# A change to a kernel

A Trainium2 kernel in Tile. Each change is traced through the code before it is run; then its result is given, and at the end why.

## The inputs

From the reference program:

~~~python
D_MODEL = 1024
BATCH = 1
SEQ = 2048
DEPTH = 1
N_MIXERS = 2
NORM_EPS = 1e-6
GLA_HEADS = 4
GLA_DK = D_MODEL // 2
GLA_DV = D_MODEL
GLA_DK_HEAD = GLA_DK // GLA_HEADS
GLA_DV_HEAD = GLA_DV // GLA_HEADS
GLA_RANK = 16
GLA_TAU = 16.0
GLA_CHUNK = 64
GLA_IN = 2 * GLA_DK + GLA_DV + GLA_RANK + GLA_DV
DSW_HEADS = 16
DSW_HEAD_DIM = D_MODEL // DSW_HEADS
DSW_WIDTH = DSW_HEADS * DSW_HEAD_DIM
DSW_GROUPS = ((128, 1), (512, 4), (2048, 16))
N_GROUPS = len(DSW_GROUPS)
DSW_IN = N_GROUPS * 3 * DSW_WIDTH + DSW_WIDTH
REL_BUCKETS = 32
REL_MAX_DIST = 2048
D_MIX = D_MODEL
M_HEADS = 4
M_DH = 96
M_W = M_HEADS * M_DH
M_CHUNK = 64
M_CONV = 4
A_HEADS = 6
A_KV = 2
A_DH = 64
A_W = A_HEADS * A_DH
A_KVW = A_KV * A_DH
WINDOW = 128
S_HEADS = 4
S_DH = 64
S_W = S_HEADS * S_DH
S_BLOCK = 128
EPS = 1e-6
SPLITS = (M_W, M_W, M_HEADS, M_HEADS, M_W,
          A_W, A_KVW, A_KVW, A_W,
          S_W, S_W, S_W, S_W)
N_IN = int(sum(SPLITS))
_drawn_inputs = setup_inputs
def setup_inputs(seed=0):
    out = dict(first_inputs(seed))
    for name, value in second_inputs(seed + 1).items():
        if name != "x":
            out[name + "_2"] = value
    return out
def setup_inputs(seed=0):
    import zlib
    import numpy as np
    out = dict(_drawn_inputs(seed))
    spreads = {}
    factors = {'g_post_2': 4.102,
     'm_conv_b_2': 6.072,
     'm_b_i_2': 64.0,
     'm_b_f_2': 24.224,
     'm_norm_g_2': 5.266,
     'm_skip_2': 8.0,
     'a_sinks_2': 25.303}
    for name, (base, spread) in spreads.items():
        noise = np.random.default_rng([zlib.crc32(name.encode()), seed]).standard_normal(out[name].shape)
        drawn = base * np.exp(spread * noise) if base else spread * noise
        out[name] = __import__('jax').numpy.asarray(drawn.astype(out[name].dtype))
    for name, factor in factors.items():
        out[name] = (out[name] * factor).astype(out[name].dtype)
    return out
~~~

## The kernel

This version passes the check below. Parts that the changes do not touch are left out, as marked.

~~~python
from contextlib import ExitStack
import numpy as np
import concourse.bass as bass
import concourse.tile as tile
from concourse import mybir
F32 = mybir.dt.float32
F32R = mybir.dt.float32r
BF16 = mybir.dt.bfloat16
U8 = mybir.dt.uint8
AF = mybir.ActivationFunctionType
OP = mybir.AluOpType
AX = mybir.AxisListType
PSUM = bass.MemoryType.PSUM
DRAM = bass.MemoryType.DRAM
S = 2048
D = 1024
T = 256
NT = S // T
NK = D // 128
EPS = 1e-6
class K:
    def __init__(self, tc, I, O, ctx):
        self.tc, self.nc, self.I, self.O, self.ctx = tc, tc.nc, I, O, ctx
        nc = self.nc
        P = self.pool
# ... lines 26 to 29 left out
        dram = lambda n, s: self.dp.tile(s, F32, name=n)
# ... lines 31 to 38 left out
        io = cp.tile([128, 128], F32, name="io")
        nc.gpsimd.iota(io, pattern=[[1, 128]], base=0, channel_multiplier=-1,
                       allow_small_or_imprecise_dtypes=True)
        self.io = io
        self.ident = cp.tile([128, 128], F32, name="ident")
        nc.vector.tensor_scalar(self.ident, io, 0.0, None, op0=OP.is_equal)
        self.ones = cp.tile([128, 128], F32, name="ones")
        nc.vector.memset(self.ones, 1.0)
        self.epsc = cp.tile([128, 1], F32, name="epsc")
# ... lines 48 to 51 left out
    def pool(self, name, bufs, space=None):
        kw = {} if space is None else dict(space=space)
        if space is not DRAM:
            kw["reuse_waits"] = "tile"
        return self.ctx.enter_context(self.tc.tile_pool(name=name, bufs=bufs, **kw))
    def phase(self, ctx, name, halves=4, hf=1, **banks):
        tp = lambda n, **kw: ctx.enter_context(self.tc.tile_pool(name=n, reuse_waits="tile", **kw))
        self.banks = banks
        self.pp = tp("ps_" + name, bufs=1, space=PSUM)
        self.wp = tp("w_" + name, bufs=1)
        self.hp = tp("h_" + name, bufs=halves)
        self.hf = hf
        return tp("sb_" + name, bufs=2)
    def behind(self, ins, before):
        self.tc.add_manual_dep(ins, before.name, mybir.DependencyInfo(mybir.DependencyClass.NoSync,
                                                                      mybir.DependencyReason.DATA), reason="table")
    def table(self, name):
        self.tab = self.nc.scalar.preload_act_table_set(name).ins
        for i in self.acts:
            self.behind(self.tab, i)
        self.acts = []
    def act(self, out, src, func, **kw):
        i = self.nc.scalar.activation(out, src, func, **kw).ins
        self.behind(i, self.tab)
        self.acts.append(i)
    def ps(self, tag, shape):
        return self.pp.tile(shape, F32, name=tag, tag=tag, bufs=self.banks[tag])
    def split(self, hi, lo, src):
        nc = self.nc
        nc.gpsimd.tensor_scalar(hi, src, 1.0, 0.0, op0=OP.mult, op1=OP.add)
        nc.vector.tensor_tensor(lo, src, hi.bitcast(F32), op=OP.subtract)
    def weights(self, src, name, n=256):
        nc = self.nc
        hi = self.wp.tile([128, NK, n], F32R, name=name + "h")
        lo = self.wp.tile([128, NK, n], F32R, name=name + "l")
        for j in range(0, NK, 2):
            st = self.sp.tile([128, 2, n], F32, name="stage", tag="stage")
            nc.sync.dma_start(st, src[:, j:j + 2, :])
            self.split(hi[:, j:j + 2, :], lo[:, j:j + 2, :], st)
        return [hi[:, k, :] for k in range(NK)], [lo[:, k, :] for k in range(NK)]
    def load_h(self, src):
        h = self.hp.tile([128, NK, T], F32, name="hf", tag="hf", bufs=self.hf)
        self.nc.sync.dma_start(h, src)
        return self.split_h(h)
    def split_h(self, h):
        his, los = [], []
        for j in range(0, NK, 4):
            hi = self.hp.tile([128, 4, T], F32R, name="hh", tag="hh")
            lo = self.hp.tile([128, 4, T], F32R, name="hl", tag="hl")
            self.split(hi, lo, h[:, j:j + 4, :])
            his += [hi[:, i, :] for i in range(4)]
            los += [lo[:, i, :] for i in range(4)]
        return his, los
    def dense3(self, out, a, ca, b, cb):
        mm = self.nc.tensor.matmul
        (ah, al), (bh, bl) = a, b
        for k in range(NK):
            mm(out, ah[k][:, ca], bh[k][:, cb], start=(k == 0), stop=False)
            mm(out, ah[k][:, ca], bl[k][:, cb], start=False, stop=False)
            mm(out, al[k][:, ca], bh[k][:, cb], start=False, stop=(k == NK - 1))
    def rstd(self, out, ss, n):
        nc = self.nc
        self.act(out, ss, AF.Ln, bias=self.epsc, scale=1.0 / n)
        self.act(out, out, AF.Exp, scale=-0.5)
    def silu_col(self, src, n, name):
        nc = self.nc
        e = self.cp.tile([128, n], F32, name=name)
        self.act(e, src, AF.Exp, scale=-1.0)
        self.act(e, e, AF.Ln, bias=self.onec)
        self.act(e, e, AF.Exp, scale=-1.0)
        nc.vector.tensor_tensor(e, src, e, op=OP.mult)
        return e
    def matvec(self, pool, w, c, col0, n):
        nc = self.nc
        acc = pool.tile([128, n], F32, name="mvacc", tag="mvacc", bufs=1)
        for k in range(NK):
            wt = pool.tile([128, n], F32, name="mvw", tag="mvw", bufs=2)
            nc.sync.dma_start(wt, w[k * 128:(k + 1) * 128, col0:col0 + n])
            for j in range(0, n, 512):
                if k == 0:
                    nc.vector.tensor_scalar(acc[:, j:j + 512], wt[:, j:j + 512], c[:, 0:1], None, op0=OP.mult)
                else:
                    nc.vector.scalar_tensor_tensor(acc[:, j:j + 512], wt[:, j:j + 512], c[:, k:k + 1],
                                                   acc[:, j:j + 512], op0=OP.mult, op1=OP.add)
        return acc
    def mod_cols(self, pool, w, c, bias, g, name):
        nc, cp = self.nc, self.cp
        G = cp.tile([128, NK], F32, name=name + "G")
        B = cp.tile([128, NK], F32, name=name + "B")
        pt = self.ps("tr", [128, 2 * NK])
        for half in range(2):
            acc = self.matvec(pool, w, c, half * D, D)
            for j in range(NK):
                nc.tensor.matmul(pt[:, half * NK + j:half * NK + j + 1], acc[:, j * 128:(j + 1) * 128], self.onec,
                                 start=True, stop=True)
        nc.vector.tensor_tensor(B, pt[:, 0:NK], bias[:, 0:NK], op=OP.add)
        nc.vector.scalar_tensor_tensor(G, pt[:, NK:2 * NK], 1.0, bias[:, NK:2 * NK], op0=OP.add, op1=OP.add)
        nc.vector.tensor_tensor(G, G, g, op=OP.mult)
        return G, B
    def column_consts(self):
        nc, cp, I = self.nc, self.cp, self.I
        def load(key, n):
            t = cp.tile([128, n], F32, name="c_" + key)
            nc.sync.dma_start(t, I[key])
            return t
        self.load_const = load
    def make_h(self, h, xs, G, B):
        nc = self.nc
        for k in range(0, NK, 2):
            pt = self.ps("mm", [128, 2, T])
# ... lines 162 to 173 left out
    def x_tile(self, wk, i):
        nc = self.nc
        x = wk.tile([128, D], F32, name="xt", tag="xt", bufs=2)
        nc.sync.dma_start(x, self.I["x"][i * 128:(i + 1) * 128, :])
        sq = wk.tile([128, D], BF16, name="xsq", tag="xsq", bufs=1)
        ss = wk.tile([128, 1], F32, name="xss", tag="xss", bufs=2)
        nc.scalar.activation(sq, x, AF.Square, accum_out=ss)
        rs = wk.tile([128, 1], F32, name="xrs", tag="xrs", bufs=2)
        self.rstd(rs, ss, D)
        nc.vector.tensor_scalar(x, x, rs, None, op0=OP.mult)
        return x
    def gla_consts(self):
        nc, cp = self.nc, self.cp
        self.smask = cp.tile([128, 8, 64], F32, name="smask")
        nc.vector.memset(self.smask, 1.0)
        nc.vector.memset(self.smask[:, :, 0:1], 0.0)
        self.cmask = cp.tile([128, 128], U8, name="cmask")
        nc.vector.tensor_scalar(self.cmask, self.io, 0.0, None, op0=OP.is_ge)
        self.at = []
        for i in range(2):
            a = cp.tile([128, 4, 128], F32, name=f"at{i}")
            nc.gpsimd.memset(a, 0.0)
            self.at.append(a)
        self.gg = cp.tile([128, 2], F32, name="gg")
        nc.sync.dma_start(self.gg, self.I["gla_g"])
        self.wal = cp.tile([17, 512], F32, name="wal")
        nc.sync.dma_start(self.wal, self.I["w_alpha"])
    def gla_pass(self, p, first):
        nc, tc, I = self.nc, self.tc, self.I
        with ExitStack() as ctx:
# ... lines 204 to 211 left out
            ST = [None, None]
            for t in range(NT):
                if first:
                    h = self.hp.tile([128, NK, T], F32, name="hf", tag="hf", bufs=self.hf)
# ... lines 216 to 223 left out
    def late_mod(self, wk, j):
        nc, I = self.nc, self.I
        w, c, col = (I["ada_w"], self.ca, 2 * D + j * 512) if j < 2 else (I["mod2_w"], self.ca2, (j - 2) * 512)
        acc = self.matvec(wk, w, c, col, 512)
        if 2 <= j < 6:
            pt = self.ps("tr", [128, 4])
# ... lines 230 to 234 left out
            else:
                G = self.G2[:, i0:i0 + 4]
# ... lines 237 to 239 left out
        pt = self.ps("tr", [1, 512])
        nc.tensor.matmul(pt, self.onec, acc, start=True, stop=True)
        row = wk.tile([1, 512], F32, name="row", tag="row", bufs=1)
        src, dst = (I["gate_b1"], self.gate1) if j < 2 else (I["gate_b2"], self.gate2)
        cs = slice((j % 2) * 512, (j % 2) * 512 + 512)
        nc.sync.dma_start(row, src[0:1, cs])
        nc.vector.tensor_tensor(row, pt, row, op=OP.add)
        if j >= 2:
            gp = wk.tile([1, 512], F32, name="gp", tag="gp", bufs=1)
# ... lines 249 to 251 left out
    def gla_tile(self, wk, p, t, hs, wq, wk_, wv0, wv1, wr0, wr1, ST):
        nc = self.nc
        mm = nc.tensor.matmul
        all_t = slice(0, T)
        v = [wk.tile([128, 2, 256], F32, name="v", tag="v", bufs=3) for _ in range(2)]
        sil = [wk.tile([128, 2, 256], F32, name="sil", tag="sil", bufs=3) for _ in range(2)]
        glr = wk.tile([17, T], F32, name="glr", tag="glr")
        nc.gpsimd.memset(glr, 1.0)
        gs = wk.tile([128, 2, 16], F32, name="gs", tag="gs")
        for i in range(2):
            tok = slice(i * 128, (i + 1) * 128)
            pv = self.ps("mm", [128, 272])
# ... lines 264 to 266 left out
        pg = self.ps("tr", [16, T])
# ... lines 268 to 270 left out
        pa = self.ps("mm", [128, 2, T])
        for hh in range(2):
            mm(pa[:, hh, :], self.wal[:, (2 * p + hh) * 128:(2 * p + hh + 1) * 128], glr, start=True, stop=True)
        la = wk.tile([128, 8, 64], F32, name="la", tag="la", bufs=1)
# ... lines 275 to 280 left out
        b = wk.tile([128, 8, 64], F32, name="b", tag="b", bufs=1)
        nc.vector.tensor_tensor_scan(b.rearrange("p a c -> p (a c)"), self.smask.rearrange("p a c -> p (a c)"), laf,
                                     0.0, op0=OP.mult, op1=OP.add)
        bm = wk.tile([128, 8, 64], F32, name="bm", tag="bm")
        nc.gpsimd.tensor_tensor(bm, b, b[:, :, 32:33].to_broadcast([128, 8, 64]), op=OP.subtract)
        E1 = wk.tile([128, 8, 64], F32, name="E1", tag="E1")
        self.act(E1, bm, AF.Exp, scale=1.0 / 16)
        self.act(bm, bm, AF.Exp, scale=-1.0 / 16)
        eb = wk.tile([128, 4, 2, 64], F32, name="eb", tag="eb", bufs=1)
        self.act(eb.rearrange("p a s c -> p (a s) c"), b, AF.Exp, scale=1.0 / 16)
        dl = wk.tile([128, 4, 2, 64], F32, name="dl", tag="dl", bufs=1)
# ... lines 292 to 294 left out
        sc = 128.0 ** -0.5
        pq = self.ps("mm", [128, 2, T])
# ... lines 297 to 301 left out
        qS = wk.tile([128, 4, 2, 64], F32, name="qS", tag="qS")
        qB = wk.tile([128, 4, 64], F32, name="qB", tag="qB", bufs=1)
# ... lines 304 to 306 left out
        pk = self.ps("mm", [128, 2, T])
# ... lines 308 to 312 left out
        kS = wk.tile([128, 4, 2, 64], F32, name="kS", tag="kS")
        kA = wk.tile([128, 4, 64], F32, name="kA", tag="kA", bufs=1)
# ... lines 315 to 317 left out
        dec = wk.tile([128, 4], F32, name="dec", tag="dec")
# ... lines 319 to 321 left out
            pv = self.ps("mm", [128, 256])
# ... lines 323 to 326 left out
            pr = self.ps("mm", [128, 2, 256])
# ... lines 328 to 334 left out
        at = self.at[t % 2]
# ... lines 336 to 339 left out
        pT = self.ps("tr", [128, 4, 128])
        for a in range(4):
            nc.tensor.transpose(pT[:, a, :], kS[:, a, :, :], self.ident)
        kT = wk.tile([128, 4, 128], F32, name="kT", tag="kT", bufs=1)
        nc.scalar.activation(kT, pT, AF.Copy)
        oT = wk.tile([128, 4, T], F32, name="oT", tag="oT", bufs=1)
        for i in range(2):
            po = self.ps("po", [128, 2, 256])
            kv = self.ps("kv", [128, 2, 256])
            last = t == NT - 1 and i == 1
            for hh in range(2):
# ... lines 351 to 354 left out
                if not last:
                    mm(kv[:, hh, :], kT[:, a, :], v[i][:, hh, :], start=True, stop=True)
                    Sn = wk.tile([128, 256], F32, name=f"S{hh}", tag=f"S{hh}")
# ... lines 358 to 363 left out
            ss = wk.tile([128, 2], F32, name="ss", tag="ss")
            og = wk.tile([128, 2, 256], F32, name="og", tag="og", bufs=1)
            for hh in range(2):
                nc.scalar.activation(og[:, hh, :], po[:, hh, :], AF.Square, accum_out=ss[:, hh:hh + 1])
            rs = wk.tile([128, 2], F32, name="rs", tag="rs")
            self.rstd(rs, ss, 256)
            for hh in range(2):
                nc.vector.scalar_tensor_tensor(og[:, hh, :], po[:, hh, :], rs[:, hh:hh + 1], sil[i][:, hh, :],
                                               op0=OP.mult, op1=OP.mult)
            pO = self.ps("tr", [128, 2, 2, 128])
            for hh in range(2):
                for e in range(2):
                    nc.tensor.transpose(pO[:, hh, e, :], og[:, hh, e * 128:(e + 1) * 128], self.ident)
            oT4 = oT.rearrange("p (h e) t -> p h e t", h=2)
            nc.scalar.activation(oT4[:, :, 0, i * 128:(i + 1) * 128], pO[:, :, 0, :], AF.Copy, scale=self.gg[:, 0:1])
            nc.vector.tensor_scalar(oT4[:, :, 1, i * 128:(i + 1) * 128], pO[:, :, 1, :], self.gg[:, 1:2], None,
                                    op0=OP.mult)
        nc.sync.dma_start(self.oT[t][:, 4 * p:4 * p + 4, :], oT)
    def block1(self):
        nc, tc, I = self.nc, self.tc, self.I
# ... lines 384 to 386 left out
        g1 = self.load_const("norm_g", NK)
        self.ca = self.silu_col(c1, NK, "ca1")
        with ExitStack() as ctx:
            mv = self.phase(ctx, "mv1", tr=1)
            self.G1, self.B1 = self.mod_cols(mv, I["ada_w"], self.ca, b1, g1, "m1")
        self.gla_consts()
        self.ca2 = self.silu_col(self.load_const("c2", NK), NK, "ca2")
        self.b2 = self.load_const("mod2_b", 24)
        self.g2 = self.load_const("g_pre", NK)
        self.G2 = self.cp.tile([128, NK], F32, name="G2")
        self.B2 = self.cp.tile([128, NK], F32, name="B2")
        self.gla_pass(0, True)
        self.gla_pass(1, False)
        self.out1_pass()
    def bcast(self, tile_, src):
        self.nc.sync.dma_start(tile_, src.to_broadcast(tile_.shape))
    def out1_pass(self):
        nc, I = self.nc, self.I
        with ExitStack() as ctx:
            wk = self.phase(ctx, "out1", mm=4, tr=2)
            W = [self.weights(I["w_out1"][j], f"wo{j}") for j in range(4)]
            gate = wk.tile([128, D], F32, name="gate", tag="gate", bufs=1)
            self.bcast(gate, self.gate1[0:1, :])
            fg = wk.tile([128, D], F32, name="fg", tag="fg", bufs=1)
            self.bcast(fg, I["final_g"][0:1, :])
            prev = None
            for t in range(NT):
                hs = self.load_h(self.oT[t])
                xs = []
                for i in range(2):
                    r0 = t * T + i * 128
                    x = wk.tile([128, D], F32, name="x", tag="x", bufs=2)
                    nc.sync.dma_start(x, I["x"][r0:r0 + 128, :])
                    xr = wk.tile([128, D], F32, name="xr", tag="xr", bufs=2)
                    for half in range(2):
                        py = self.ps("mm", [128, 512])
# ... lines 423 to 428 left out
                    st = wk.tile([128, 4], F32, name="st", tag="st")
                    sq = wk.tile([128, D], BF16, name="sq", tag="sq", bufs=1)
# ... lines 431 to 436 left out
                    xn = wk.tile([128, D], F32, name="xn", tag="xn", bufs=4)
# ... lines 438 to 443 left out
    def put_h2(self, wk, t, xs):
        h = wk.tile([128, NK, T], F32, name="h2", tag="h2", bufs=1)
        self.make_h(h, xs, self.G2, self.B2)
        self.nc.sync.dma_start(self.h2T[t], h)
    def fm(self, out, W, c0, hs):
        self.dense3(out, W, slice(c0, c0 + 128), hs, slice(0, T))
    def stack_k(self, ka, kb, pk, cols):
        nc = self.nc
        nc.scalar.activation(ka[0:64, cols], pk[0:64, :], AF.Copy)
        nc.scalar.activation(kb[64:128, cols], pk[64:128, :], AF.Copy)
        nc.vector.tensor_tensor(ka[64:128, cols], pk[0:64, :], ka[0:64, cols].bitcast(F32), op=OP.subtract)
        nc.vector.tensor_tensor(kb[0:64, cols], pk[64:128, :], kb[64:128, cols].bitcast(F32), op=OP.subtract)
    def stack_q(self, qs, pq):
        nc = self.nc
        for h in range(2):
            src = pq[h * 64:h * 64 + 64, :]
            own = qs[h * 64:h * 64 + 64, h, 0, :]
            for half in range(2):
                nc.scalar.activation(qs[half * 64:half * 64 + 64, h, 0, :], src, AF.Copy)
            for half in range(2):
                nc.vector.tensor_tensor(qs[half * 64:half * 64 + 64, h, 1, :], src, own.bitcast(F32), op=OP.subtract)
    def stick_pass(self):
        nc, I = self.nc, self.I
        mm = nc.tensor.matmul
        with ExitStack() as ctx:
            wk = self.phase(ctx, "stick", halves=3, mm=2, z=2, aT=2, po0=1, po1=1)
            self.table("sigmoid_and_others")
            wk_ = self.weights(I["c_w"][1], "sk")
            wq = self.weights(I["c_w"][0], "sq")
            wv = self.weights(I["c_wx"], "sv", 264)
            wz = self.weights(I["c_w"][2], "sz")
            kst = [wk.tile([128, S], F32R, name=f"kst{h}", tag=f"kst{h}", bufs=1) for h in range(4)]
            v = wk.tile([128, S // 128, 256], F32, name="sv", tag="sv", bufs=1)
            zero = self.cp.tile([128, 1], F32, name="zero")
            nc.vector.memset(zero, 0.0)
            for t in range(NT):
                hs = self.load_h(self.h2T[t])
                qs, sz = [], wk.tile([128, 2, T], F32, name="sz", tag="sz")
                for b in range(2):
                    p = self.ps("mm", [128, T])
                    self.fm(p, wk_, b * 128, hs)
                    self.stack_k(kst[2 * b], kst[2 * b + 1], p, slice(t * T, t * T + T))
                for b in range(2):
                    p = self.ps("mm", [128, T])
                    self.fm(p, wq, b * 128, hs)
                    q = wk.tile([128, 2, 2, T], F32R, name=f"q{b}", tag=f"q{b}")
                    self.stack_q(q, p)
                    qs.append(q)
                for i in range(2):
                    p = self.ps("mm", [128, 264])
                    self.dense3(p, hs, slice(i * 128, i * 128 + 128), wv, slice(0, 264))
                    nc.scalar.activation(v[:, 2 * t + i, :], p[:, 0:256], AF.Copy)
                    nc.vector.tensor_copy(self.gsm[:, 2 * t + i, :], p[:, 256:264])
                pz = self.ps("mm", [128, 2, T])
                for b in range(2):
                    self.fm(pz[:, b, :], wz, b * 128, hs)
                self.act(sz, pz, AF.Sigmoid)
                nc.vector.tensor_tensor(sz, pz, sz, op=OP.mult)
                y = wk.tile([128, 2, T], F32, name="ys", tag="ys", bufs=1)
                for i in range(2):
                    for b in range(2):
                        self.stick_rows(wk, 2 * t + i, b, qs[b], i, kst, v, zero, y, sz)
                nc.sync.dma_start(self.yT[t][:, 6:8, :], y)
    def stick_rows(self, wk, n, b, q, i, kst, v, zero, y, sz):
        nc = self.nc
        mm = nc.tensor.matmul
        po = self.ps(f"po{b}", [128, 128])
        carry = [None, None]
        end = (n + 1) * 128
        first = True
        while end > 0:
            w = min(512, end)
# ... lines 516 to 518 left out
            for h in range(2):
                pz = self.ps("z", [128, w])
                ks = kst[2 * b + h][:, s0:end]
                mm(pz, q[:, h, 0, i * 128:i * 128 + 128], ks, start=True, stop=False)
                mm(pz, q[:, h, 1, i * 128:i * 128 + 128], ks, start=False, stop=True)
                be = wk.tile([128, 512], F32, name="be", tag="be", bufs=4)
                ke = wk.tile([128, 516], F32, name="ke", tag="ke", bufs=4)
                self.act(ke[:, 0:w], pz, AF.Sigmoid, scale=-0.125)
                self.act(be[:, 0:w], pz, AF.Sigmoid, scale=0.125)
                if first:
                    for tl, fill in ((ke, 1.0), (be, 0.0)):
                        d = tl[:, w - 128:w]
                        nc.gpsimd.affine_select(d, d, pattern=[[-1, 128]], compare_op=OP.is_gt, fill=fill, base=0,
                                                channel_multiplier=1)
                    nc.gpsimd.memset(ke[:, w:w + 1], 1.0)
                else:
                    nc.gpsimd.tensor_scalar(ke[:, w:w + 1], carry[h], 1.0, 0.0, op0=OP.mult, op1=OP.add)
                nc.vector.tensor_tensor_scan(ke[:, 0:w][:, ::-1], ke[:, 0:w][:, ::-1], zero.to_broadcast([128, w]),
                                             ke[:, w:w + 1], op0=OP.mult, op1=OP.add)
                nc.vector.tensor_tensor(be[:, 0:w], be[:, 0:w], ke[:, 1:w + 1], op=OP.mult)
                carry[h] = ke[:, 0:1]
                pa = self.ps("aT", [128, 4, 128])
                for j in range(nb):
                    nc.tensor.transpose(pa[:, j, :], be[:, j * 128:(j + 1) * 128], self.ident)
                aT = wk.tile([128, 4, 128], F32, name="aT", tag="aT", bufs=3)
                if h == 0:
                    nc.scalar.activation(aT[:, 0:nb, :], pa[:, 0:nb, :], AF.Copy)
                else:
                    nc.vector.tensor_copy(aT[:, 0:nb, :], pa[:, 0:nb, :])
                aTs.append(aT)
            for j in range(nb):
                for h in range(2):
                    c = (2 * b + h) * 64
                    mm(po[h * 64:h * 64 + 64, :], v[:, s0 // 128 + j, c:c + 64], aTs[h][:, j, :],
                       start=first and j == 0, stop=s0 == 0 and j == nb - 1)
            first = False
            end = s0
        nc.vector.tensor_tensor(y[:, b, i * 128:i * 128 + 128], po, sz[:, b, i * 128:i * 128 + 128], op=OP.mult)
    def silu_exp(self, out, src, tmp):
        nc = self.nc
        self.act(tmp, src, AF.Exp, scale=-1.0)
        self.act(tmp, tmp, AF.Ln, bias=self.onec)
        self.act(tmp, tmp, AF.Exp, scale=-1.0)
        nc.vector.tensor_tensor(out, src, tmp, op=OP.mult)
    def swa_pass(self):
        nc, I = self.nc, self.I
        with ExitStack() as ctx:
            wk = self.phase(ctx, "swa", mm=2, sc=2, pT=2, po=1, tr=1)
            self.table("natural_log_exp_and_others")
            W = [self.weights(I["d_w"][j], f"aw{j}") for j in range(4)]
            sink = wk.tile([128, 6], F32, name="sink", tag="sink", bufs=1)
            self.bcast(sink, I["sinks"][0:1, :])
            rel = wk.tile([128, 256], F32, name="rel", tag="rel", bufs=1)
            nc.gpsimd.iota(rel, pattern=[[-1, 256]], base=128, channel_multiplier=1,
                           allow_small_or_imprecise_dtypes=True)
            bias = wk.tile([128, 3, 2, 256], F32, name="bias", tag="bias", bufs=1)
            for g in range(3):
                for kv in range(2):
                    bt = bias[:, g, kv, :]
                    nc.vector.tensor_scalar(bt, rel, -float(np.float32(2.0 ** (-8.0 * (kv * 3 + g + 1) / 6))), None,
                                            op0=OP.mult)
                    nc.gpsimd.affine_select(bt, bt, pattern=[[-1, 256]], compare_op=OP.is_ge, fill=-1e30, base=128,
                                            channel_multiplier=1)
                    nc.gpsimd.affine_select(bt, bt, pattern=[[1, 256]], compare_op=OP.is_gt, fill=-1e30, base=0,
                                            channel_multiplier=-1)
            kold, v = None, {}
            for t in range(NT):
                hs = self.load_h(self.h2T[t])
                p = self.ps("mm", [128, T])
                self.fm(p, W[1], 128, hs)
                kst = [wk.tile([128, T + 128], F32R, name=f"akst{h}", tag=f"akst{h}") for h in range(2)]
                self.stack_k(kst[0], kst[1], p, slice(128, T + 128))
                if t:
                    for h in range(2):
                        nc.gpsimd.tensor_scalar(kst[h][:, 0:128], kold[h][:, T:T + 128].bitcast(F32), 1.0, 0.0,
                                                op0=OP.mult, op1=OP.add)
                kold = kst
                p = self.ps("mm", [128, T])
                self.fm(p, W[2], 0, hs)
                vf = wk.tile([128, T], F32, name="vf", tag="vf", bufs=1)
                nc.scalar.activation(vf, p, AF.Copy)
                pt = self.ps("tr", [128, 2, 128])
                for i in range(2):
                    nc.tensor.transpose(pt[:, i, :], vf[:, i * 128:(i + 1) * 128], self.ident)
                for i in range(2):
                    v[2 * t + i] = wk.tile([128, 128], F32, name="av", tag="av", bufs=5)
                    nc.vector.tensor_copy(v[2 * t + i], pt[:, i, :])
                qs = []
                for g in range(3):
                    p = self.ps("mm", [128, T])
                    self.fm(p, W[g // 2], (g % 2) * 128, hs)
                    q = wk.tile([128, 2, 2, T], F32R, name=f"q{g}", tag=f"q{g}")
                    self.stack_q(q, p)
                    qs.append(q)
                sz = wk.tile([128, 3, T], F32, name="az", tag="az")
                for g in range(3):
                    p = self.ps("mm", [128, T])
                    self.fm(p, W[2 + (g + 1) // 2], ((g + 1) % 2) * 128, hs)
                    self.silu_exp(sz[:, g, :], p, sz[:, g, :])
                y = wk.tile([128, 3, T], F32, name="ya", tag="ya", bufs=1)
                for i in range(2):
                    self.swa_rows(wk, 2 * t + i, i, qs, kst, v, bias, sink, y, sz)
                nc.sync.dma_start(self.yT[t][:, 3:6, :], y)
                if t == 3:
                    self.mlstm_stats(wk)
    def swa_rows(self, wk, n, i, qs, kst, v, bias, sink, y, sz):
        nc = self.nc
        mm = nc.tensor.matmul
        lo = 128 if n == 0 else 0
        nb = 1 if n == 0 else 2
        mx = wk.tile([128, 6], F32, name="mx", tag="mx")
        den = wk.tile([128, 6], F32, name="den", tag="den")
        es = wk.tile([128, 6], F32, name="es", tag="es")
        ss = []
        for g in range(3):
            p = self.ps("sc", [128, 2, 256])
            for kv in range(2):
                ks = kst[kv][:, i * 128 + lo:i * 128 + 256]
                for part in range(2):
                    mm(p[:, kv, lo:], qs[g][:, kv, part, i * 128:i * 128 + 128], ks, start=part == 0, stop=part == 1)
            s = wk.tile([128, 2, 256], F32, name="s", tag="s", bufs=6)
            nc.vector.scalar_tensor_tensor(s[:, :, lo:], p[:, :, lo:], 0.125, bias[:, g, :, lo:],
                                           op0=OP.mult, op1=OP.add)
            nc.vector.tensor_reduce(mx[:, 2 * g:2 * g + 2], s[:, :, lo:], axis=AX.X, op=OP.max)
            ss.append(s)
        nc.vector.tensor_tensor(mx, mx, sink, op=OP.max)
        nc.vector.tensor_scalar(mx, mx, -1.0, None, op0=OP.mult)
        nc.vector.tensor_tensor(es, sink, mx, op=OP.add)
        for g in range(3):
            for kv in range(2):
                j = 2 * g + kv
                self.act(ss[g][:, kv, lo:], ss[g][:, kv, lo:], AF.Exp, bias=mx[:, j:j + 1],
                                     accum_out=den[:, j:j + 1])
        self.act(es, es, AF.Exp)
        nc.vector.tensor_tensor(den, den, es, op=OP.add)
        nc.vector.reciprocal(den, den)
        for g in range(3):
            for kv in range(2):
                j = 2 * g + kv
                nc.vector.tensor_scalar(ss[g][:, kv, lo:], ss[g][:, kv, lo:], den[:, j:j + 1], None, op0=OP.mult)
        po = self.ps("po", [128, 3, 128])
        pTs = {}
        for sb in range(2 - nb, 2):
            for kv in range(2):
                pt = self.ps("pT", [128, 3, 128])
                for g in range(3):
                    nc.tensor.transpose(pt[:, g, :], ss[g][:, kv, sb * 128:(sb + 1) * 128], self.ident)
                pT = wk.tile([128, 3, 128], F32, name="pT", tag="pT", bufs=4)
                if kv == 0:
                    nc.scalar.activation(pT, pt, AF.Copy)
                else:
                    nc.vector.tensor_copy(pT, pt)
                pTs[sb, kv] = pT
        for sb in range(2 - nb, 2):
            for kv in range(2):
                mm(po[kv * 64:kv * 64 + 64, :, :], v[n - 1 + sb][:, kv * 64:kv * 64 + 64], pTs[sb, kv],
                   start=sb == 2 - nb, stop=sb == 1)
        nc.vector.tensor_tensor(y[:, :, i * 128:i * 128 + 128], po, sz[:, :, i * 128:i * 128 + 128], op=OP.mult)
    def mlstm_stats(self, wk):
        nc, I = self.nc, self.I
        NC = S // 128
        one = lambda n, s: wk.tile(s, F32, name=n, tag=n, bufs=1)
        bif = one("bif", [128, 8])
        self.bcast(bif, I["m_bif"][0:1, :])
        g = one("gate8", [128, NC, 8])
        nc.vector.tensor_tensor(g, self.gsm, bif[:, None, :].to_broadcast([128, NC, 8]), op=OP.add)
        x, e = g[:, :, 4:8], one("ge", [128, NC, 4])
        nc.scalar.activation(e, x, AF.Abs)
        self.act(e, e, AF.Exp, scale=-1.0)
        self.act(e, e, AF.Ln, bias=self.onec)
        nc.vector.scalar_tensor_tensor(x, x, 0.0, e, op0=OP.min, op1=OP.subtract)
        rm = one("rmask", [4, 4, 128])
        nc.gpsimd.memset(rm, 1.0)
        nc.gpsimd.memset(rm[:, :, 0:1], 0.0)
        mp = one("mprev", [4, NC + 1])
        nc.vector.memset(mp[:, 0:1], 0.0)
        self.mst = self.cp.tile([128, NC, 3, 4], F32, name="mst")
        flat = lambda a: a.rearrange("p c t -> p (c t)")
        for c0 in range(0, NC, 4):
            li, b, m = one("liR", [4, 4, 128]), one("lfR", [4, 4, 128]), one("mR", [4, 4, 128])
            for half, dst in ((0, li), (4, b)):
                pt = self.ps("tr", [4, 4, 128])
                for j in range(4):
                    nc.tensor.transpose(pt[:, j, :], g[:, c0 + j, half:half + 4], self.ident)
                nc.vector.tensor_copy(dst, pt)
            nc.vector.tensor_tensor_scan(flat(m), flat(b), flat(li), mp[:, c0:c0 + 1], op0=OP.add, op1=OP.max)
            nc.vector.tensor_copy(mp[:, c0 + 1:c0 + 5], m[:, :, 127])
            nc.vector.tensor_tensor_scan(flat(b), flat(rm), flat(b), 0.0, op0=OP.mult, op1=OP.add)
            pt = self.ps("tr", [128, 4, 3, 4])
            def columns(j, src):
                for c in range(4):
                    nc.tensor.transpose(pt[:, c, j, :], src[:, c, :], self.ident[0:4, 0:4])
            nc.vector.tensor_tensor(li, li, b, op=OP.subtract)
            columns(0, li)
            nc.vector.tensor_tensor(b, b, m, op=OP.subtract)
            ts = slice(c0 * 128, c0 * 128 + 512)
            nc.sync.dma_start(self.rows[0][:, ts], flat(b))
            ws = one("wsR", [4, 4, 128])
            nc.vector.tensor_tensor(ws, li, b[:, :, 127:128].to_broadcast([4, 4, 128]), op=OP.add)
            self.act(ws, ws, AF.Exp)
            columns(1, ws)
            win = one("winR", [4, 4, 128])
            nc.vector.tensor_tensor(win, b, mp[:, c0:c0 + 4, None].to_broadcast([4, 4, 128]), op=OP.add)
            self.act(win, win, AF.Exp)
            nc.sync.dma_start(self.rows[1][:, ts], flat(win))
            self.act(m, m, AF.Exp, scale=-1.0)
            columns(2, m)
            nc.vector.tensor_copy(self.mst[:, c0:c0 + 4], pt)
    def mlstm_pass(self):
        nc, I = self.nc, self.I
        mm = nc.tensor.matmul
        with ExitStack() as ctx:
            wk = self.phase(ctx, "mlstm", mm=2, qk=1, st=1, nu=1, tr=2, kv=1)
            W = [self.weights(I["e_w"][j], f"mw{j}") for j in range(4)]
            W.append(self.weights(I["e_wh"], "mw4", 128))
            one = lambda n, s: wk.tile(s, F32, name=n, tag=n, bufs=1)
            def const(key, shape):
                t = one("c_" + key, shape)
                nc.sync.dma_start(t, I[key])
                return t
# ... lines 739 to 743 left out
            for t in range(NT):
                hs = self.load_h(self.h2T[t])
                bc = []
                for j in range(2):
                    bc.append(wk.tile([128, 4, T], F32, name=f"bc{j}", tag=f"bc{j}", bufs=2 - j))
                    nc.sync.dma_start(bc[j], self.rows[j:j + 1, :, t * T:t * T + T].to_broadcast([128, 4, T]))
                ub = wk.tile([128, 3, T + 3], F32, name="ub", tag="ub")
# ... lines 751 to 755 left out
                cu = wk.tile([128, 3, T], F32, name="cu", tag="cu")
                ca = wk.tile([128, 3, T], F32, name="ca", tag="ca", bufs=1)
                for j in range(3):
                    p = self.ps("mm", [128, T])
# ... lines 760 to 767 left out
                vf = wk.tile([128, 3, T], F32, name="vf", tag="vf", bufs=1)
                for j in range(3):
                    p = self.ps("mm", [128, T])
# ... lines 771 to 773 left out
                for i in range(2):
                    pt = self.ps("tr", [128, 3, 128])
                    for j in range(3):
                        nc.tensor.transpose(pt[:, j, :], vf[:, j, i * 128:(i + 1) * 128], self.ident)
                    v = wk.tile([128, 4, 98], F32, name="v", tag="v", bufs=3)
# ... lines 779 to 782 left out
                qT = wk.tile([96, 4, T], F32, name="qT", tag="qT")
                kT = wk.tile([96, 4, T], F32, name="kT", tag="kT")
                for w, dst, scale in ((wk_, kT, 1.0), (wq, qT, 96.0 ** -0.5)):
                    for hp in range(2):
                        p = self.ps("qk", [96, 2, T])
# ... lines 788 to 795 left out
                sz = wk.tile([128, 3, T], F32, name="mz", tag="mz")
                for j in range(3):
                    p = self.ps("mm", [128, T])
                    self.fm(p, W[(6 + j) // 2], ((6 + j) % 2) * 128, hs)
                    self.silu_exp(sz[:, j, :], p, sz[:, j, :])
                y = wk.tile([128, 3, T], F32, name="ym", tag="ym", bufs=1)
# ... lines 802 to 804 left out
    def mlstm_chunk(self, wk, c, i, qT, kT, v, bc, Cs, cu, y, sz, hg, sk):
        nc = self.nc
        mm = nc.tensor.matmul
# ... lines 808 to 810 left out
        w = wk.tile([128, 4, 128], F32, name="w", tag="w")
# ... lines 812 to 820 left out
        if Cs is not None:
            qw = wk.tile([96, 4, 128], F32, name="qw", tag="qw", bufs=1)
# ... lines 823 to 827 left out
        if not last:
            pt = self.ps("tr", [128, 4, 96])
            for h in range(4):
                nc.tensor.transpose(pt[:, h, :], kT[:, h, tok], self.ident[0:96, 0:96])
            kw = wk.tile([128, 4, 96], F32, name="kw", tag="kw", bufs=1)
            nc.vector.tensor_tensor(kw, pt, mst[:, c, 1, :, None].to_broadcast([128, 4, 96]), op=OP.mult)
            pk = self.ps("kv", [96, 4, 97])
            for h in range(4):
                mm(pk[:, h, :], kw[:, h, :], v[:, h, 0:97], start=True, stop=True)
            Cn = wk.tile([96, 4, 97], F32, name="Cn", tag="Cn")
# ... lines 838 to 845 left out
        sm = wk.tile([128, 4, 4], F32, name="sm", tag="sm")
        r, ss, d, hn = sm[:, 0, :], sm[:, 1, :], sm[:, 2, :], wk.tile([128, 4, 96], F32, name="hn", tag="hn")
# ... lines 848 to 853 left out
        nc.vector.tensor_tensor(ss, ss, d, op=OP.mult)
        self.rstd(ss, ss, 96)
        nc.vector.tensor_tensor(r, r, ss, op=OP.mult)
        nc.vector.tensor_tensor(hn, pn[:, :, 0:96], r[:, :, None].to_broadcast([128, 4, 96]), op=OP.mult)
        pt = self.ps("tr", [128, 3, 128])
        hf = hn.rearrange("p h e -> p (h e)")
# ... lines 860 to 867 left out
    def out2_pass(self):
        nc, I = self.nc, self.I
        with ExitStack() as ctx:
            wk = self.phase(ctx, "out2", mm=6)
            W = [self.weights(I["w_out2"][j], f"wp{j}") for j in range(4)]
            gg = wk.tile([128, D], F32, name="gg2", tag="gg2", bufs=1)
            self.bcast(gg, self.gate2[0:1, :])
            for t in range(NT):
                hs = self.load_h(self.yT[t])
                for i in range(2):
                    r0 = t * T + i * 128
                    x = wk.tile([128, D], F32, name="x", tag="x", bufs=3)
                    nc.sync.dma_start(x, self.x1[r0:r0 + 128, :])
                    st = wk.tile([128, 4], F32, name="st", tag="st")
                    sq = wk.tile([128, D], BF16, name="sq", tag="sq", bufs=1)
                    pys = []
                    for half in range(2):
                        py = self.ps("mm", [128, 512])
# ... lines 886 to 893 left out
                    y = wk.tile([128, D], F32, name="y", tag="y", bufs=3)
# ... lines 895 to 900 left out
    def block2(self):
        self.gsm = self.cp.tile([128, S // 128, 8], F32, name="gsm")
        self.stick_pass()
        self.swa_pass()
        self.mlstm_pass()
        self.out2_pass()
MBLK = (((0, 0),), ((1, 0), (2, 1)), ((3, 1), (4, 2)), ((5, 2),))
def prep(inp):
    f = lambda a: np.ascontiguousarray(np.asarray(a))
    col = lambda a: f(np.asarray(a).reshape(-1, 128).T)
    W = {}
# ... lines 912 to 929 left out
    row = lambda a: f(np.asarray(a).reshape(1, -1))
# ... lines 931 to 941 left out
    MU, MV, MI, MZ, AQ, AK, AV, AZ, SQ, SK, SV, SZ = 0, 384, 768, 776, 1160, 1544, 1672, 1800, 2184, 2440, 2696, 2952
# ... lines 943 to 966 left out
def build(tc, I, O):
    with ExitStack() as ctx:
        k = K(tc, I, O, ctx)
        k.block1()
        k.block2()
def kernel(**inputs):
# ... lines 973 to 975 left out
    W = prep(inputs)
    I, arrays = {}, {}
    for key, a in W.items():
        arrays[f"in_{key}"] = a
        I[key] = nc.dram_tensor(f"in_{key}", a.shape, mybir.dt.from_np(a.dtype), kind="ExternalInput").ap()
    out = nc.dram_tensor("out", (S, D), F32, kind="ExternalOutput").ap()
# ... lines 982 to 986 left out
~~~

## The check

Each version is built for the chip and then run in the instruction-level simulator with its race detector on. The run must end, and the outputs must be finite and agree with the reference within bounds. A version can fail by a data race, a semaphore race, a deadlock, NaN or inf, wrong values, a read of memory that it has not written, or a refusal by the build. The simulator fills memory that was never written with NaN and refuses most reads of bytes that still belong to an earlier tile. Tile gives a tile its slot at its first write; tiles of one tag take their slots in the order in which the code first writes them, while other ready work may be reordered; a deadlock over slots is found when the kernel is built.

## Change 1, to the kernel above

~~~diff
--- before.py
+++ after.py
@@ -54,13 +54,15 @@
         if space is not DRAM:
             kw["reuse_waits"] = "tile"
         return self.ctx.enter_context(self.tc.tile_pool(name=name, bufs=bufs, **kw))
-    def phase(self, ctx, name, halves=4, hf=1, **banks):
+    def scratch(self, ctx, name, bufs):
+        return ctx.enter_context(self.tc.tile_pool(name=name, bufs=bufs, side="right", reuse_waits="tile"))
+    def phase(self, ctx, name, halves=4, hf=1, pool_lo=(), **banks):
         tp = lambda n, **kw: ctx.enter_context(self.tc.tile_pool(name=n, reuse_waits="tile", **kw))
         self.banks = banks
         self.pp = tp("ps_" + name, bufs=1, space=PSUM)
         self.wp = tp("w_" + name, bufs=1)
         self.hp = tp("h_" + name, bufs=halves)
-        self.hf = hf
+        self.hf, self.pool_lo = hf, pool_lo
         return tp("sb_" + name, bufs=2)
     def behind(self, ins, before):
         self.tc.add_manual_dep(ins, before.name, mybir.DependencyInfo(mybir.DependencyClass.NoSync,
@@ -76,10 +78,10 @@
         self.acts.append(i)
     def ps(self, tag, shape):
         return self.pp.tile(shape, F32, name=tag, tag=tag, bufs=self.banks[tag])
-    def split(self, hi, lo, src):
+    def split(self, hi, lo, src, eng=None):
         nc = self.nc
         nc.gpsimd.tensor_scalar(hi, src, 1.0, 0.0, op0=OP.mult, op1=OP.add)
-        nc.vector.tensor_tensor(lo, src, hi.bitcast(F32), op=OP.subtract)
+        (eng or nc.vector).tensor_tensor(lo, src, hi.bitcast(F32), op=OP.subtract)
     def weights(self, src, name, n=256):
         nc = self.nc
         hi = self.wp.tile([128, NK, n], F32R, name=name + "h")
@@ -94,11 +96,12 @@
         self.nc.sync.dma_start(h, src)
         return self.split_h(h)
     def split_h(self, h):
+        nc = self.nc
         his, los = [], []
         for j in range(0, NK, 4):
             hi = self.hp.tile([128, 4, T], F32R, name="hh", tag="hh")
             lo = self.hp.tile([128, 4, T], F32R, name="hl", tag="hl")
-            self.split(hi, lo, h[:, j:j + 4, :])
+            self.split(hi, lo, h[:, j:j + 4, :], nc.gpsimd if j in self.pool_lo else None)
             his += [hi[:, i, :] for i in range(4)]
             los += [lo[:, i, :] for i in range(4)]
         return his, los
@@ -121,11 +124,11 @@
         self.act(e, e, AF.Exp, scale=-1.0)
         nc.vector.tensor_tensor(e, src, e, op=OP.mult)
         return e
-    def matvec(self, pool, w, c, col0, n):
+    def matvec(self, pool, w, c, col0, n, bufs=2):
         nc = self.nc
         acc = pool.tile([128, n], F32, name="mvacc", tag="mvacc", bufs=1)
         for k in range(NK):
-            wt = pool.tile([128, n], F32, name="mvw", tag="mvw", bufs=2)
+            wt = pool.tile([128, n], F32, name="mvw", tag="mvw", bufs=bufs)
             nc.sync.dma_start(wt, w[k * 128:(k + 1) * 128, col0:col0 + n])
             for j in range(0, n, 512):
                 if k == 0:
@@ -140,7 +143,7 @@
         B = cp.tile([128, NK], F32, name=name + "B")
         pt = self.ps("tr", [128, 2 * NK])
         for half in range(2):
-            acc = self.matvec(pool, w, c, half * D, D)
+            acc = self.matvec(pool, w, c, half * D, D, 6)
             for j in range(NK):
                 nc.tensor.matmul(pt[:, half * NK + j:half * NK + j + 1], acc[:, j * 128:(j + 1) * 128], self.onec,
                                  start=True, stop=True)
@@ -387,7 +390,9 @@
         g1 = self.load_const("norm_g", NK)
         self.ca = self.silu_col(c1, NK, "ca1")
         with ExitStack() as ctx:
-            mv = self.phase(ctx, "mv1", tr=1)
+            self.banks = dict(tr=1)
+            self.pp = ctx.enter_context(self.tc.tile_pool(name="ps_mv", bufs=1, space=PSUM, reuse_waits="tile"))
+            mv = self.scratch(ctx, "mv1", 1)
             self.G1, self.B1 = self.mod_cols(mv, I["ada_w"], self.ca, b1, g1, "m1")
         self.gla_consts()
         self.ca2 = self.silu_col(self.load_const("c2", NK), NK, "ca2")
@@ -456,12 +461,15 @@
     def stack_q(self, qs, pq):
         nc = self.nc
         for h in range(2):
-            src = pq[h * 64:h * 64 + 64, :]
-            own = qs[h * 64:h * 64 + 64, h, 0, :]
-            for half in range(2):
-                nc.scalar.activation(qs[half * 64:half * 64 + 64, h, 0, :], src, AF.Copy)
-            for half in range(2):
-                nc.vector.tensor_tensor(qs[half * 64:half * 64 + 64, h, 1, :], src, own.bitcast(F32), op=OP.subtract)
+            own, other = slice(h * 64, h * 64 + 64), slice(64 - h * 64, 128 - h * 64)
+            nc.scalar.activation(qs[own, h, :], pq[own, :], AF.Copy)
+            nc.scalar.activation(qs[other, h, :], pq[own, :], AF.Copy)
+            nc.vector.tensor_tensor(qs[own, 2, :], pq[own, :], qs[own, h, :].bitcast(F32), op=OP.subtract)
+    def qk(self, out, qs, h, qt, ks):
+        mm = self.nc.tensor.matmul
+        own = slice(h * 64, h * 64 + 64)
+        mm(out, qs[:, h, qt], ks, start=True, stop=False)
+        mm(out, qs[own, 2, qt], ks[own], start=False, stop=True)
     def stick_pass(self):
         nc, I = self.nc, self.I
         mm = nc.tensor.matmul
@@ -474,6 +482,7 @@
             wz = self.weights(I["c_w"][2], "sz")
             kst = [wk.tile([128, S], F32R, name=f"kst{h}", tag=f"kst{h}", bufs=1) for h in range(4)]
             v = wk.tile([128, S // 128, 256], F32, name="sv", tag="sv", bufs=1)
+            self.nmul = 0
             zero = self.cp.tile([128, 1], F32, name="zero")
             nc.vector.memset(zero, 0.0)
             for t in range(NT):
@@ -486,7 +495,7 @@
                 for b in range(2):
                     p = self.ps("mm", [128, T])
                     self.fm(p, wq, b * 128, hs)
-                    q = wk.tile([128, 2, 2, T], F32R, name=f"q{b}", tag=f"q{b}")
+                    q = wk.tile([128, 3, T], F32R, name=f"q{b}", tag=f"q{b}")
                     self.stack_q(q, p)
                     qs.append(q)
                 for i in range(2):
@@ -519,8 +528,7 @@
             for h in range(2):
                 pz = self.ps("z", [128, w])
                 ks = kst[2 * b + h][:, s0:end]
-                mm(pz, q[:, h, 0, i * 128:i * 128 + 128], ks, start=True, stop=False)
-                mm(pz, q[:, h, 1, i * 128:i * 128 + 128], ks, start=False, stop=True)
+                self.qk(pz, q, h, slice(i * 128, i * 128 + 128), ks)
                 be = wk.tile([128, 512], F32, name="be", tag="be", bufs=4)
                 ke = wk.tile([128, 516], F32, name="ke", tag="ke", bufs=4)
                 self.act(ke[:, 0:w], pz, AF.Sigmoid, scale=-0.125)
@@ -535,7 +543,9 @@
                     nc.gpsimd.tensor_scalar(ke[:, w:w + 1], carry[h], 1.0, 0.0, op0=OP.mult, op1=OP.add)
                 nc.vector.tensor_tensor_scan(ke[:, 0:w][:, ::-1], ke[:, 0:w][:, ::-1], zero.to_broadcast([128, w]),
                                              ke[:, w:w + 1], op0=OP.mult, op1=OP.add)
-                nc.vector.tensor_tensor(be[:, 0:w], be[:, 0:w], ke[:, 1:w + 1], op=OP.mult)
+                eng = nc.gpsimd if self.nmul % 4 == 3 else nc.vector
+                self.nmul += 1
+                eng.tensor_tensor(be[:, 0:w], be[:, 0:w], ke[:, 1:w + 1], op=OP.mult)
                 carry[h] = ke[:, 0:1]
                 pa = self.ps("aT", [128, 4, 128])
                 for j in range(nb):
@@ -563,7 +573,7 @@
     def swa_pass(self):
         nc, I = self.nc, self.I
         with ExitStack() as ctx:
-            wk = self.phase(ctx, "swa", mm=2, sc=2, pT=2, po=1, tr=1)
+            wk = self.phase(ctx, "swa", pool_lo=(4,), mm=2, sc=2, pT=2, po=1, tr=1)
             self.table("natural_log_exp_and_others")
             W = [self.weights(I["d_w"][j], f"aw{j}") for j in range(4)]
             sink = wk.tile([128, 6], F32, name="sink", tag="sink", bufs=1)
@@ -607,7 +617,7 @@
                 for g in range(3):
                     p = self.ps("mm", [128, T])
                     self.fm(p, W[g // 2], (g % 2) * 128, hs)
-                    q = wk.tile([128, 2, 2, T], F32R, name=f"q{g}", tag=f"q{g}")
+                    q = wk.tile([128, 3, T], F32R, name=f"q{g}", tag=f"q{g}")
                     self.stack_q(q, p)
                     qs.append(q)
                 sz = wk.tile([128, 3, T], F32, name="az", tag="az")
@@ -619,8 +629,10 @@
                 for i in range(2):
                     self.swa_rows(wk, 2 * t + i, i, qs, kst, v, bias, sink, y, sz)
                 nc.sync.dma_start(self.yT[t][:, 3:6, :], y)
-                if t == 3:
-                    self.mlstm_stats(wk)
+                if t == 0:
+                    self.mlstm_gates(wk)
+                if 2 <= t < 6:
+                    self.mlstm_stats(wk, (t - 2) * 4)
     def swa_rows(self, wk, n, i, qs, kst, v, bias, sink, y, sz):
         nc = self.nc
         mm = nc.tensor.matmul
@@ -634,8 +646,7 @@
             p = self.ps("sc", [128, 2, 256])
             for kv in range(2):
                 ks = kst[kv][:, i * 128 + lo:i * 128 + 256]
-                for part in range(2):
-                    mm(p[:, kv, lo:], qs[g][:, kv, part, i * 128:i * 128 + 128], ks, start=part == 0, stop=part == 1)
+                self.qk(p[:, kv, lo:], qs[g], kv, slice(i * 128, i * 128 + 128), ks)
             s = wk.tile([128, 2, 256], F32, name="s", tag="s", bufs=6)
             nc.vector.scalar_tensor_tensor(s[:, :, lo:], p[:, :, lo:], 0.125, bias[:, g, :, lo:],
                                            op0=OP.mult, op1=OP.add)
@@ -653,9 +664,8 @@
         nc.vector.tensor_tensor(den, den, es, op=OP.add)
         nc.vector.reciprocal(den, den)
         for g in range(3):
-            for kv in range(2):
-                j = 2 * g + kv
-                nc.vector.tensor_scalar(ss[g][:, kv, lo:], ss[g][:, kv, lo:], den[:, j:j + 1], None, op0=OP.mult)
+            nc.gpsimd.tensor_tensor(ss[g][:, :, lo:], ss[g][:, :, lo:],
+                                    den[:, 2 * g:2 * g + 2, None].to_broadcast([128, 2, 256 - lo]), op=OP.mult)
         po = self.ps("po", [128, 3, 128])
         pTs = {}
         for sb in range(2 - nb, 2):
@@ -674,7 +684,7 @@
                 mm(po[kv * 64:kv * 64 + 64, :, :], v[n - 1 + sb][:, kv * 64:kv * 64 + 64], pTs[sb, kv],
                    start=sb == 2 - nb, stop=sb == 1)
         nc.vector.tensor_tensor(y[:, :, i * 128:i * 128 + 128], po, sz[:, :, i * 128:i * 128 + 128], op=OP.mult)
-    def mlstm_stats(self, wk):
+    def mlstm_gates(self, wk):
         nc, I = self.nc, self.I
         NC = S // 128
         one = lambda n, s: wk.tile(s, F32, name=n, tag=n, bufs=1)
@@ -693,8 +703,13 @@
         mp = one("mprev", [4, NC + 1])
         nc.vector.memset(mp[:, 0:1], 0.0)
         self.mst = self.cp.tile([128, NC, 3, 4], F32, name="mst")
+        self.mtmp = g, rm, mp
+    def mlstm_stats(self, wk, c0):
+        nc = self.nc
+        one = lambda n, s: wk.tile(s, F32, name=n, tag=n, bufs=1)
+        g, rm, mp = self.mtmp
         flat = lambda a: a.rearrange("p c t -> p (c t)")
-        for c0 in range(0, NC, 4):
+        if True:
             li, b, m = one("liR", [4, 4, 128]), one("lfR", [4, 4, 128]), one("mR", [4, 4, 128])
             for half, dst in ((0, li), (4, b)):
                 pt = self.ps("tr", [4, 4, 128])
~~~

### Trace

1. The diff, hunk by hunk.
- `scratch` (new SBUF pool, `side="right"`); `phase` gains `pool_lo`.
- `split` takes an engine for the subtract; `split_h` gives it to GpSimd when `j in self.pool_lo`.
- `matvec` takes `bufs` for tag `mvw`; `mod_cols` passes 6.
- `block1`: the mv1 phase becomes PSUM pool `ps_mv` (`tr=1`) plus `scratch`.
- `stack_q` writes a `[128, 3, T]` tile; new `qk` issues a 128-row and a 64-row matmul into one PSUM output.
- `stick_pass`: `nmul`, tags `q{b}` shrink; `stick_rows` calls `qk` on tag `z`; every fourth `be` multiply moves to GpSimd.
- `swa_pass`: `pool_lo=(4,)`, tags `q{g}` shrink; `mlstm_gates` at t=0, `mlstm_stats` at t=2..5.
- `swa_rows` calls `qk` on tag `sc`; normalisation moves to GpSimd.
- `mlstm_stats` is split in two; `g`, `rm`, `mp` pass through `self.mtmp`.

2. mv1 pools. `mod_cols` uses `self.ps("tr", ...)`, `pool` and `cp` only, so the missing `wp`, `hp`, `hf`, `pool_lo` are not read there. `mvw` takes 6 × 4 KiB and `mvacc` 4 KiB, 28 KiB per partition, far from the limit. `pool_lo` is first read in `split_h`, after a later `phase` call has set it; that call inside `gla_pass` is left out. `side="right"` is a builder option the printed lines cannot settle.

3. `stack_q`: is every read byte written? h=0: own=0:64, other=64:128. h=1: own=64:128, other=`slice(0, 64)`. Planes 0 and 1 are written on all 128 partitions with the high part of head h. Plane 2 gets head 0's low part on 0:64 and head 1's on 64:128. `qk` reads `qs[:, h, qt]` and `qs[own, 2, qt]`, both written. The subtract has one PSUM input and one SBUF input, both starting at h*64, so the two-quadrant SBUF hang condition does not arise.

4. `qk` arithmetic. `stack_k` leaves `ka` with k_hi on 0:64 and k_lo on 64:128; `kb` with k_hi on 64:128 and k_lo on 0:64. Head h uses `kst[2*b+h]` or `kst[kv]`, so `ks[own]` is k_hi for both heads. First matmul: q_hi·k_hi + q_hi·k_lo. Second: q_lo·k_hi. The dropped term is q_lo·k_lo, the same term `dense3` omits; it is the product of two rounding residues, second order in size. `ks[own]` slices dim 0 of the AP, so lhsT and rhs both start at partition h*64, as the tile position requires.

5. `qk` row tiles: can two row tiles write one bank at once? The Trainium skill, "PSUM — Partial Sum Buffer", states that different row tiles must not write one bank simultaneously, that software must order them, and that the measured collision was between row tiles of one tiling mode. TensorE neighbours in `swa_rows`, for one g, all into one bank (`[128, 2, 256]` fp32 = 2048 bytes):
- kv=0: rows 0:128, start, columns lo:256
- kv=0: rows 0:64, accumulate
- kv=1: rows 0:128, start, columns 256+lo:512
- kv=1: rows 64:128, accumulate

The two 64-row matmuls are different row tiles of one mode in one bank. Between them stands a matmul using all 128 rows, which overlaps both. Matmuls start in program order, and the array rows of tile 0:64 are needed by the full matmul, so the two 64-row writes are not adjacent in the array. Tile gives two TensorE instructions queue order only, so no semaphore separates them. Whether a 128-row matmul followed by a 64-row one counts as a row-tile conflict, the Trainium skill does not say. This suspicion stays open as a possible race. In `stick_rows` each h gets its own `pz` tile, so only the 128-row/64-row pair shares a bank.

6. Written-bits in `sc`. kv=0's group ends before kv=1's `start=True` clears the bank's bits; data stay, and no later accumulate targets kv=0's columns. The second matmul of each group has M=128, so it adds onto the same four quadrants its start matmul set. For n=0, lo=128 and only `[:, :, lo:]` is written and read.

7. GpSimd operands. `split`: `lo`, `src`, `hi` are SBUF tiles from `hp`; the preceding GpSimd instruction writes `hi` on the same partitions, and Tile tracks the read after write. GpSimd already writes an F32R output in the `tensor_scalar` of `split`; a `tensor_tensor` with F32R output on GpSimd is new, and no rule against it appears in the Trainium skill, which leaves a small build risk. `be`, `ke` are SBUF; the multiply reads `ke[:, 1:w+1]`, written by the scan and by the memset or carry copy at column w. `ss[g]` and `den` are SBUF; `den[:, 2g:2g+2]` broadcast to `[128, 2, 256-lo]` matches j=2g+kv, and `reciprocal` precedes it in program order under Tile's dependency. No moved instruction touches PSUM.

8. Slots for `ke`, `be` (4 each). `carry[h]` holds a `ke` slot until the next chunk's copy: two old plus two new live tiles, 4. The moved multiply reads `ke` and writes `be` of the current chunk and waits for no slot, so no cycle is added. With `nmul` = 3, 7, 11 the GpSimd case always falls on h=1.

9. `mlstm_gates` at t=0. It reads `self.gsm`, fully written in `stick_pass` for indices 0..15 before `swa_pass`. `g`, `rm`, `mp` have their own tags with `bufs=1`, allocated once, and stay live until t=5. The active table is `natural_log_exp_and_others`, holding Exp and Ln.

10. `mlstm_stats` trips. t=2,3,4,5 gives c0=0,4,8,12, all four former trips. c0=0 reads `mp[:, 0:1]` (memset) and writes 1:5; c0=4 reads column 4 and writes 5:9; c0=12 writes 13:17 of 17 columns. `win` reads `mp[:, c0:c0+4]`, written by then. `self.mst` and `self.rows` are complete at t=5, before `mlstm_pass` reads them. Tag `tr` has one bank. Order: vf transposes at t, two stats transposes, the `[128,4,3,4]` tile, then vf transposes at t+1. Each tile's readers depend only on work earlier in program order, so the single slot turns over. The `act` chain adds edges only to the table load.

11. Space. `q` tiles fall from 4096 to 3072 bytes each; the stats tiles keep their sizes in the same pool. PSUM in swa stays 2+2+2+1+1 = 8 banks.

12. Weighing. No certain fault shows in the printed lines. Values, written bytes and slot order close in steps 3, 4, 6, 8 and 10. The riskiest new access is `mm(out, qs[own, 2, qt], ks[own], start=False, stop=True)` into the shared `sc` bank; the full-row `mm(out, qs[:, h, qt], ks, start=True, stop=False)` between the two 64-row writes is what separates them, though no semaphore does. A bank conflict there is possible; a build refusal over `side` or the GpSimd F32R output ranks lower. The forecast is a pass, with modest confidence.

Verdict before the run: it passes the check (chance of passing: 57 in 100).

### Result

The version failed with a data race.

~~~text
PsumBankConflict: PSUM bank conflict (core 0): PE WRITE(sc_16321) and the earlier PE WRITE(sc_16321) both use PSUM bank 3, partitions 0-31, and nothing orders them: the earlier instruction is PE instruction #10144 and engine PE is only synchronized with PE instructions through #10094. PSUM collision: two Tensor Engine matmuls from different row tiles (stationary operands at SBUF partitions 0 and 64, tiling mode 64x128) write the same PSUM bank quadrant (partitions 0-127 and 0-127) without ordering. The PE array runs different row tiles of one tiling mode concurrently; on trn2 this is NRT error 1004 (PSUM_COLLISION) at 4 or more fp32 columns per matmul and silently wrong sums at 1-2 columns.
Prior Instruction I-16323 :  PE Matmult out=[dt.float32@sc_16321_set+128:[[512, 128], [1, 128]]] in=[dt.float32r@akst0_16093_set+128:[[384, 64], [1, 128]], dt.float32r@q0_16158_set+512:[[768, 64], [1, 128]]] start_tensor_calc=False stop_tensor_calc=True tile_size=(64, 128) tile_position=(0, 0) 
Current Instruction I-16325 :  PE Matmult out=[dt.float32@sc_16321_set+384:[[512, 128], [1, 128]]] in=[dt.float32r@akst1_16094_set+24704:[[384, 64], [1, 128]], dt.float32r@q0_16158_set+49664:[[768, 64], [1, 128]]] start_tensor_calc=False stop_tensor_calc=True tile_size=(64, 128) tile_position=(64, 0)  update:S[PE_49]+=4
~~~

## Trying a fix

Step 5 found this pair, but the check does not count the full-row matmul between as ordering it: I-16323 (rows 0-63, offset 128) and I-16325 (rows 64-127, offset 384) share `sc_16321`, bank 3. A bank per `kv` separates them; `sc=2` already supplies two, keeping the 64-row saving. `stick_rows` already has `pz` per `h`.

~~~diff
--- before.py
+++ after.py
@@ -644,11 +644,11 @@
         ss = []
         for g in range(3):
-            p = self.ps("sc", [128, 2, 256])
+            s = wk.tile([128, 2, 256], F32, name="s", tag="s", bufs=6)
             for kv in range(2):
+                p = self.ps("sc", [128, 256])
                 ks = kst[kv][:, i * 128 + lo:i * 128 + 256]
-                self.qk(p[:, kv, lo:], qs[g], kv, slice(i * 128, i * 128 + 128), ks)
-            s = wk.tile([128, 2, 256], F32, name="s", tag="s", bufs=6)
-            nc.vector.scalar_tensor_tensor(s[:, :, lo:], p[:, :, lo:], 0.125, bias[:, g, :, lo:],
-                                           op0=OP.mult, op1=OP.add)
+                self.qk(p[:, lo:], qs[g], kv, slice(i * 128, i * 128 + 128), ks)
+                nc.vector.scalar_tensor_tensor(s[:, kv, lo:], p[:, lo:], 0.125, bias[:, g, kv, lo:],
+                                               op0=OP.mult, op1=OP.add)
             nc.vector.tensor_reduce(mx[:, 2 * g:2 * g + 2], s[:, :, lo:], axis=AX.X, op=OP.max)
             ss.append(s)
~~~

Each `sc` tile now takes one row tile's 64-row matmul, and a slot is written again only after the vector read of its former tile, which waits on that tile's matmuls. The 1 KiB tile still pads to one bank, so PSUM stays at 8, and `s` is complete before `tensor_reduce`. The slots turn over one at a time. A later fault in the spread `mlstm_stats` trips could have been hidden, but steps 9 and 10 hold, so a pass is likely. Chance of passing: 89 in 100.

The patched version passed the check.

The pass confirms that the separate `sc` tiles cure the fault; it was not run on a chip. The 64-row matmuls of `qk` stay. Given up: a `g` now takes both `sc` slots, so the next group's first score matmul waits for the vector read of this group's `kv=0` tile, where formerly the next group had a bank of its own, and the vector engine evacuates scores in six instructions per `swa_rows` call, formerly three. `stick_rows` needs no mending.

## Why change 1 failed

Software must synchronize different row tiles of one tiling mode that write the same quadrants of one PSUM bank. The rule comes from the message and the Trainium skill, "PSUM — Partial Sum Buffer". Before the change the score matmuls shared the bank too, but all of them used 128 rows.

On a chip, overlap at 128 columns would raise error 1004; whether the full-row matmul between prevents the overlap was not run.

The trace in hindsight. Step 5 listed the exact pair, quoted the rule and noted that "no semaphore separates them". It also softened the finding with "the array rows of tile 0:64 are needed by the full matmul, so the two 64-row writes are not adjacent in the array". Step 12 carried that into its weighing, saying the full-row matmul "is what separates them". That an intervening matmul synchronizes the two was assumed. The printed code showed one `sc` tile, two 64-row tiles at partitions 0 and 64, and queue order only from Tile, which breaks the cited rule on every `swa_rows` call and called for a forecast of failure.

Step 5 also drifted to the 128-row/64-row pairing, which the message does not report; that pairing remains in the patched version and passed. Steps 10 and 11 hold. The lower-ranked build risks, `side="right"` and the GpSimd F32R output, also remain in the patched version and were not refused.

To carry over. When a change cuts a matmul's contraction to a partition slice, list the row tiles that write each PSUM bank. Two tiles of one mode at different start rows that write the same quadrant of one bank need a cure such as a wait or an explicit drain between them, separate PSUM tiles or full-row operands; a full-row matmul issued between them did not satisfy the check.
